# A change to a kernel

A Trainium2 kernel in raw Bass. Each change is traced through the code before it is run; then its result is given, and at the end why.

## The inputs

From the reference program:

~~~python
D_MODEL = 1024
BATCH = 1
SEQ = 512
DEPTH = 2
CHUNK = 64
N_MIXERS = 4
RMS_EPS = 1e-6
A_HEADS = 16
A_HEAD_DIM = D_MODEL // A_HEADS
A_WIDTH = A_HEADS * A_HEAD_DIM
A_LEFT_CHUNKS = 8
A_BAND = (A_LEFT_CHUNKS + 1) * CHUNK
A_MAX_REL = 256
A_REL_SIZE = (CHUNK - 1) + A_MAX_REL + 1
SG_FF = 6 * D_MODEL
SG_HALF = SG_FF // 2
SG_GROUPS = 8
SG_WINDOW = 128
GLA_HEADS = 4
GLA_KEY_WIDTH = D_MODEL // 2
GLA_VALUE_WIDTH = D_MODEL
GLA_DK = GLA_KEY_WIDTH // GLA_HEADS
GLA_DV = GLA_VALUE_WIDTH // GLA_HEADS
GLA_GATE_RANK = 16
GLA_TAU = 16.0
GLA_IN_WIDTH = 2 * GLA_KEY_WIDTH + 2 * GLA_VALUE_WIDTH + GLA_GATE_RANK
SB_HEADS = 16
SB_HEAD_DIM = D_MODEL // SB_HEADS
SB_WIDTH = SB_HEADS * SB_HEAD_DIM
SB_BLOCK = 128
FFN_HIDDEN = 4 * D_MODEL
DEPTH_2 = 1
ATTN_WIDTH = 512
N_HEADS = 8
HEAD_DIM = 64
N_KV_GROUPS = 2
HEADS_PER_GROUP = N_HEADS // N_KV_GROUPS
KV_WIDTH = N_KV_GROUPS * HEAD_DIM
CMP_LEN = 32
CMP_STRIDE = 16
CMP_HIDDEN = 256
SEL_BLOCK = 64
SEL_TOPN = 16
def setup_inputs(seed=0):
    out = dict(first_inputs(seed))
    for name, value in second_inputs(seed + 1).items():
        if name != "x":
            out[name + "_2"] = value
    return out
def setup_inputs(seed=0):
    import zlib
    import numpy as np
    out = dict(_drawn_inputs(seed))
    spreads = {}
    factors = {'norm_mix': 3.529,
     'a_q_gain': 8.0,
     'a_k_gain': 8.0,
     'a_rel_bias': 3.118,
     'b_v_gain': 6.637,
     'b_b_s': 5.618,
     'b_ada_2': 8.0,
     'norm_g_2': 8.0,
     'q_norm_g_2': 8.0,
     'k_cmp_norm_g_2': 21.679,
     'k_slc_norm_g_2': 8.0,
     'k_win_norm_g_2': 8.0,
     'cmp_pos_k_2': 8.0,
     'cmp_pos_v_2': 8.0,
     'cmp_w1_k_2': 6.278,
     'cmp_w2_k_2': 6.613,
     'ssm_a_re_2': 64.0,
     'ssm_a_im_2': 64.0,
     'ssm_log_dt_2': 64.0,
     'ssm_b_re_2': 64.0,
     'ssm_b_im_2': 64.0,
     'ssm_c_re_2': 64.0,
     'ssm_c_im_2': 64.0,
     'glu_w_2': 3.521,
     'glu_b_2': 200.0}
    for name, (base, spread) in spreads.items():
        noise = np.random.default_rng([zlib.crc32(name.encode()), seed]).standard_normal(out[name].shape)
        drawn = base * np.exp(spread * noise) if base else spread * noise
        out[name] = __import__('jax').numpy.asarray(drawn.astype(out[name].dtype))
    for name, factor in factors.items():
        out[name] = (out[name] * factor).astype(out[name].dtype)
    return out
~~~

## The kernel

This version passes the check below. Parts that the changes do not touch are left out, as marked.

~~~python
import concourse.bass as bass
from concourse import mybir
from concourse.alu_op_type import AluOpType as ALU
from contextlib import ExitStack
import math
F32 = mybir.dt.float32
F32R = mybir.dt.float32r
ACT = mybir.ActivationFunctionType
AX = mybir.AxisListType
P = 128
T = 512
D = 1024
KT = D // P
TT = T // P
# ... lines 15 to 18 left out
N_AOUT = 4
# ... lines 20 to 22 left out
QUARTERS = 4
CHUNKS = 3
# ... lines 25 to 39 left out
S_HOUT = S_HGLU + 1
N_SLABS = S_HOUT + 4
# ... lines 42 to 47 stand in the diff
CMP_N, CMP_PAD = 31, 32
G_ALL, CH, ST, L = 32, 16, 64, 8
NCH = T // L
GB = 8
# ... lines 52 to 54 left out
def program(nc, I, out):
    ctx = ExitStack()
    with ctx:
        sems = {}
        def sem(name):
            if name not in sems:
                sems[name] = ctx.enter_context(nc.semaphore(name))
            return sems[name]
        def sb(name, shape, dt=F32):
            return ctx.enter_context(nc.sbuf_tensor(name, shape, dt))
        ARENA = nc.sbuf_base + 31 & ~31
        placed = [0]
        def at(name, offset, shape, dt=F32):
            size = 4 * math.prod(shape[1:])
            assert ARENA + offset + size <= nc.sbuf_usable_end, (name, offset, size)
            return nc.alloc_sbuf_tensor_at(name, shape, dt, offset=ARENA + offset)
        def seq(name, shape, dt=F32):
            o = placed[0]
            placed[0] += 4 * math.prod(shape[1:]) + 31 & ~31
            return at(name, o, shape, dt)
        K = 1024
        placed[0] = 109 * K
        xT = seq("xT", [P, KT, T])
# ... lines 78 to 84 left out
        mod_s = seq("mod_s", [P, 16])
        norm_g = seq("norm_g", [P, 5, KT])
        mod_a = seq("mod_a", [P, KT])
        ident = seq("ident", [P, P])
        ones = seq("ones", [P, P])
        eps = seq("eps", [P, 1])
        rstd = seq("rstd", [P, 32])
# ... lines 92 to 120 stand in the diff
        b_ws = at("b_ws", 80 * K, [P, SG_GROUPS, P])
        b_bs = at("b_bs", 84 * K, [P, SG_GROUPS, P])
# ... lines 123 to 126 left out
        uT = at("uT", 16 * K, [P, 4, T])
        hq = at("hq", 24 * K, [P, 4, T])
# ... lines 129 to 138 stand in the diff
        h_kn = at("h_kn", 64 * K, [P, TT, 256])
        h_kr = at("h_kr", 68 * K, [P, TT, 256])
# ... lines 141 to 150 left out
        h_flag = seq("h_flag", [P, TT])
# ... lines 152 to 178 left out
        U = at("U", 24 * K, [NCH, G_ALL, L * CH])
        UT = at("UT", 40 * K, [P, G_ALL, NCH])
# ... lines 181 to 210 left out
        ps = [ctx.enter_context(nc.psum_tensor(f"ps{b}", [P, 512], F32)) for b in range(8)]
        block = ctx.enter_context(nc.Block())
        class Count:
# ... lines 214 to 218 left out
            def add(self, name, n=1):
                self.at[name] = self.at.get(name, 0) + n
                return self(name)
            def base(self, name):
                return self.at.get(name, 0)
            def loop(self, eng, turns, turn):
                self.turn, before = turn, dict(self.at)
                with eng.Fori(0, turns) as reg:
                    self.reg = reg
                    yield reg
                for name, n in self.at.items():
                    assert n - before.get(name, 0) == turn.get(name, 0), (name, n - before.get(name, 0), turn.get(name, 0))
                    self.at[name] = before.get(name, 0) + turns * turn.get(name, 0)
                self.reg, self.turn = None, {}
        def ps_of(c):
            return ps[c.base("bank") % 8]
        def wait(eng, name, value):
            if not isinstance(value, int) or value > 0:
                eng.wait_ge(sem(name), value)
        A_WALK = [("p", 0), ("p", 1), ("x", 0), ("p", 2), ("x", 1), ("p", 3), ("x", 2), ("v", 0), ("x", 3), ("v", 1)]
        UNITS_A = [(h, it) for h in range(A_HEADS) for it in range(TT)]
        UNITS_H = [(i, g, it, br) for i in range(4) for g in range(H_GROUPS) for it in range(TT) for br in range(N_BR)]
        NUA, NUH = len(UNITS_A), len(UNITS_H)
        @block.sync
# ... lines 243 to 248 stand in the diff
                for s in range(2):
                    sp.wait_ge(sem("lo_done"), i * 2 + (s - 1))
                    sp.dma_start(w_raw[:, s, :], I["slabs"][i * 2 + s]).then_inc(sem(f"raw_in{s}"), 16)
            for m in range(KT):
                sp.wait_ge(sem("x_final"), m + 1)
                sp.dma_start(out[:, m, :], xT[:, m, :]).then_inc(sem("stored"), 16)
            sp.wait_ge(sem("stored"), 16 * KT)
        @block.gpsimd
        def _(gp):
            for s in range(2):
                gp.dma_start(cond[:, s, :], I["c"][s:s + 1, :].to_broadcast([P, D])).then_inc(sem("c_in"), 16)
            gp.memset(ones[:], 1.0).then_inc(sem("ones_set"), 1)
# ... lines 261 to 270 stand in the diff
                    gp.wait_ge(sem("s_done"), TT * (h - 2))
                gp.dma_start(a_bias[:, h % 3, :], I["a_bias"][h]).then_inc(sem(f"bias_in{h % 3}"), 16)
                ada(16 + 2 * h, 18 + 2 * h)
            with gp.Fori(0, ADA_TILES // 2) as i:
                for s in range(2):
                    gp.wait_ge(sem("ada_used"), i * 2 + (ADA_TILES + s - 1))
                    gp.dma_start(ada_raw[:, s, :], I["ada"][i * 2 + (ADA_TILES + s)]).then_inc(sem(f"ada_in{s}"), 16)
# ... lines 278 to 282 left out
                    gp.wait_ge(sem("ada_used"), i * 2 + (2 * ADA_TILES + s - 1))
                    gp.dma_start(ada_raw[:, s, :], I["ada"][i * 2 + (2 * ADA_TILES + s)]).then_inc(sem(f"ada_in{s}"), 16)
            gp.wait_ge(sem("ada_used"), N_ADA)
# ... lines 286 to 301 left out
        def _(pe):
            c = Count()
            mm = nc.tensor.matmul
            def bank(full=False):
                wait(pe, "acc_free", c("bank", -7))
                b = ps_of(c)
                c.add("bank")
                return b
            def three(o, w, x, start, stop, weights_move=False):
                for n, (a, b) in enumerate(((0, 0), (0, 1), (1, 0))):
                    l, r = (x[a], w[b]) if weights_move else (w[a], x[b])
                    last = mm(o, l, r, start=start and n == 0, stop=stop and n == 2)
                return last
            def slab_t(x, nk=KT, tiles=2, ready=None, first=True, final=True, after=None, banks=None, n=T):
                s = c.base("slab") % 2
                wait(pe, "lo_done", c("slab", 1))
                for m in range(tiles):
                    b = banks[m] if banks else bank()
# ... lines 320 to 325 stand in the diff
                    last.then_inc(sem("slab_used" if m == tiles - 1 else "acc_full"), 1)
                    if after:
                        after(m)
                if ready:
                    c.add(ready[1], nk)
                c.add("slab")
            def tile_of(hi, lo):
                return (lambda k: hi[:, k, :]), (lambda k: lo[:, k, :])
            H = tile_of(h_hi, h_lo)
            def panel_natural():
                bs = [bank() for _ in range(TT)]
                for half in range(2):
                    s = c.base("slab") % 2
                    wait(pe, "lo_done", c("slab", 1))
                    for t in range(TT):
# ... lines 341 to 346 stand in the diff
                            last.then_inc(sem("slab_used"), 1)
# ... lines 348 to 366 stand in the diff
                    w = a.shape[0]
# ... lines 368 to 413 stand in the diff
                else:
                    pe.wait_ge(sem("qn_done"), p + 1)
                    for b in range(4):
                        transposes([a_qn[:, p % 2, t, b * P:(b + 1) * P] for t in range(TT)], "xp_full")
            pe.wait_ge(sem("acc_free"), c("bank"))
            def score_a(u):
                h, it = u
                r = slice(HD * (h % 2), HD * (h % 2) + HD)
                return a_qT[r, h // 2, it * P:(it + 1) * P], a_kT[r, h // 2, 0:P * (it + 1)], P * (it + 1)
            attention(UNITS_A, score_a, lambda u, j: a_v[:, j, u[0] * HD:(u[0] + 1) * HD], "")
            pe.wait_ge(sem("o_done"), NUA)
# ... lines 425 to 435 stand in the diff
            for ch in range(CHUNKS):
                for s in range(4):
                    def mix(m):
                        gm = KT * ch + 2 * s + m
                        if gm == 0:
                            pe.wait_ge(sem("bv_scaled"), TT)
                        b = bank()
                        for t in range(TT):
# ... lines 444 to 454 stand in the diff
            b = bank()
            for t in range(TT):
                for k in range(KT):
                    last = three(b[:, t * 24:(t + 1) * 24], (wg_hi[:, k, :], wg_lo[:, k, :]),
                                 (h_hi[:, k, t * P:(t + 1) * P], h_lo[:, k, t * P:(t + 1) * P]), k == 0, k == KT - 1, weights_move=True)
            last.then_inc(sem("gates_full"), 1)
# ... lines 461 to 478 left out
            for kind in range(2):
                for g in range(H_GROUPS):
                    for m in range(2):
                        col = (kind * 2 + g) * HD
                        last = mm(b[0:CMP_PAD, col:col + HD], hdn[:, kind, m, g * CMP_PAD:(g + 1) * CMP_PAD], w2c[:, kind, m, :],
# ... lines 484 to 487 left out
            pe.wait_ge(sem("acc_free"), c("bank"))
            def score_h(u):
                i, g, it, br = u
# ... lines 491 to 494 left out
            def value_h(u, j):
                i, g, it, br = u
# ... lines 497 to 509 left out
            for blk in range(NBLK):
# ... lines 511 to 514 left out
                for q in range(2):
                    b = bank()
                    for g in range(4):
                        last = mm(b[0:CH, g * P:(g + 1) * P], bbo[:, 4 * q + g, :], Hc[:, 4 * q + g, 0:L * CH], start=True, stop=True)
                    last.then_inc(sem("kt_full"), 1)
                pe.wait_ge(sem("gt_done"), 2 * (blk + 1))
                for q in range(2):
                    b = bank()
                    for g in range(GB):
                        last = mm(b[:, g * NCH:(g + 1) * NCH], Gt[:, g, q * P:(q + 1) * P], UT[:, blk * GB + g, :], start=True, stop=True)
# ... lines 525 to 528 left out
                for g in range(GB):
# ... lines 530 to 532 left out
                    last = mm(o1, Hs[:, g, CH:], t_b[:, g, 0:NCH - 1], start=False, stop=True)
# ... lines 534 to 547 left out
        def _(act):
            c = Count()
            A = nc.scalar.activation
            def split():
                n = c.base("split")
                if c.reg is None and n >= N_SLABS:
                    return
                s = n % 2
                act.wait_ge(sem(f"raw_in{s}"), (c("split", -s) if c.reg is None else c("split", -s)) * 8 + 16)
                wait(act, "slab_used", c("split", -1))
                A(w_hi[s][:], w_raw[:, s, :], ACT.Copy).then_inc(sem("hi_done"), 1)
                c.add("split")
            def full(m, tiles=2):
                if m == tiles - 1:
                    act.wait_ge(sem("slab_used"), c("slab", 1))
                else:
                    act.wait_ge(sem("acc_full"), c.add("full"))
                b = ps_of(c)
                c.add("bank")
                return b
            def skip_t(tiles=2):
                split()
                c.add("full", tiles - 1)
                c.add("bank", tiles)
                c.add("slab")
            def natural(use):
                split()
                c.add("slab")
                split()
# ... lines 577 to 589 stand in the diff
                        act.wait_ge(sem("npre"), (KT - 1) * (n - 1) + k + 1)
                    else:
                        act.wait_ge(sem("acc_free"), c("bank"))
                    A(h_hi[:, k, :], pre[:, k, :], ACT.Identity, bias=mod[:, shift + k:shift + k + 1]).then_inc(sem("nhi"), 1)
# ... lines 594 to 634 stand in the diff
            act.wait_ge(sem("c_in"), 32)
            for s in range(2):
# ... lines 637 to 650 stand in the diff
                    natural(None)
                else:
                    c.add("bank", 4)
            attention(UNITS_A, lambda u: P * (u[1] + 1), "")
            for i in range(KT):
# ... lines 656 to 663 stand in the diff
            for p in range(6):
                natural(lambda t, b: A(b_v[:, t, p * 512:(p + 1) * 512], b[:], ACT.Gelu).then_inc(sem("bv_done"), 1))
            act.wait_ge(sem("v_red"), 1)
            A(stat[:, 0:TT], stat[:, 0:TT], ACT.Sqrt, bias=eps[:], scale=1.0 / SG_HALF).then_inc(sem("v_std"), 1)
            for ch in range(CHUNKS):
                for s in range(4):
                    split()
                    for m in range(2):
                        b = full(m)
                        wait(act, "acc_free", c("bank", -1))
                        A(b_u[:], b[:], ACT.Gelu).then_inc(sem("bu_done"), 1)
                        c.add("bank")
# ... lines 676 to 683 stand in the diff
            def square_q(t, b):
                A(h_sq[:, t, :], b[:], ACT.Square).then_inc(sem("h_sq_done"), 1)
            natural(square_q)
            act.wait_ge(sem("h_red"), 1)
            A(rstd[:], stat[:], ACT.Sqrt, bias=eps[:], scale=1.0 / HD).then_inc(sem("h_std"), 1)
            act.wait_ge(sem("hq_done"), 1)
            def square_k(t, b):
                A(h_t1[:, t, :, :], b[:, 0:256].rearrange("p (a b) -> p a b", b=32), ACT.Square).then_inc(sem("h_sq_done"), 1)
# ... lines 692 to 737 left out
                    act.wait_ge(sem("acc_free"), c("bank", -2))
# ... lines 739 to 745 left out
        def _(dve):
            c = Count()
            V = nc.vector
            tt, ts_, stt, cp = V.tensor_tensor, V.tensor_scalar, V.scalar_tensor_tensor, V.tensor_copy
            def step(ins, *more):
                for i in (ins, *more):
                    i.then_inc(sem("dve_step"), 1)
                    c.add("step")
                dve.wait_ge(sem("dve_step"), c("step"))
            def split():
                n = c.base("split")
                if c.reg is None and n >= N_SLABS:
                    return
                s = n % 2
                dve.wait_ge(sem("hi_done"), c("split", 1))
                tt(w_lo[s][:], w_raw[:, s, :], w_hi[s][:].bitcast(F32), ALU.subtract).then_inc(sem("lo_done"), 1)
                c.add("split")
            def full(m, tiles=2):
                if m == tiles - 1:
                    dve.wait_ge(sem("slab_used"), c("slab", 1))
                else:
                    dve.wait_ge(sem("acc_full"), c.add("full"))
                b = ps_of(c)
                c.add("bank")
                return b
            def free(ins, n=1):
                ins.then_inc(sem("acc_free"), n)
# ... lines 773 to 794 stand in the diff
            def natural(use):
                split()
                c.add("slab")
                split()
# ... lines 799 to 809 stand in the diff
                    ts_(diag[:, t, :], ident[:], rstd[:, t:t + 1], None, ALU.mult).then_inc(sem("ndiag"), 1)
                dve.wait_ge(sem("nbc"), n)
                b = ps_of(c)
                c.add("bank")
                for k in range(KT):
                    ins = stt(pre[:, k, :], xT[:, k, :], mod_a[:, k:k + 1], b[:], ALU.mult, ALU.mult)
                    if k < KT - 1:
                        ins.then_inc(sem("npre"), 1)
                    else:
                        free(ins)
                for k in range(KT):
# ... lines 821 to 847 stand in the diff
                            o = 2 * s + m
                            b = full(m)
                            dve.wait_ge(sem("relu_done"), c("hid", o + 1))
                            if o >= 2:
                                dve.wait_ge(sem("hid_lo_done"), c("hid", o - 1))
                            free(stt(relu2[:, o % 2, :], b[:], 0.0, relu[:, o % 2, :], ALU.max, ALU.mult))
# ... lines 854 to 863 stand in the diff
            dve.wait_ge(sem("consts_in"), 96)
            dve.wait_ge(sem("ones_set"), 2)
# ... lines 866 to 871 stand in the diff
                    banks = {}
                    natural(lambda t, b: banks.setdefault(t, b))
                    dve.wait_ge(sem("a_sq_done"), TT * (p + 1))
                    V.tensor_reduce(stat[:], a_sq[:].rearrange("p t (h d) -> p (t h) d", d=HD), AX.X, ALU.add).then_inc(sem("a_red"), 1)
# ... lines 876 to 890 left out
            def mask_a(u):
                h, it = u
                if it == 0:
                    dve.wait_ge(sem(f"bias_in{h % 3}"), 16 * (h // 3 + 1))
                return a_bias[:, h % 3, P * (TT - 1 - it):T]
# ... lines 896 to 904 stand in the diff
                tt(h_lo[:, i, :], ps_of(c)[:], h_hi[:, i, :].bitcast(F32), ALU.subtract).then_inc(sem("xo_lo"), 1)
# ... lines 906 to 912 stand in the diff
            dve.wait_ge(sem("bws_in"), 32)
            V.memset(b_ws[HD:P, :, 0:HD], 0.0).then_inc(sem("bws_masked"), 1)
            for p in range(6):
                def sq(t, b):
                    dve.wait_ge(sem("bv_done"), TT * p + t + 1)
                    v = b_v[:, t, p * 512:(p + 1) * 512]
                    free(V.tensor_tensor_reduce(out=b[:], in0=v, in1=v, scale=1.0, scalar=0.0, op0=ALU.mult, op1=ALU.add,
                                                accum_out=vss[:, t, p:p + 1]))
# ... lines 921 to 927 left out
            for ch in range(CHUNKS):
                for s in range(4):
                    split()
                    for m in range(2):
# ... lines 932 to 936 left out
                        if gm:
                            dve.wait_ge(sem("g_lo_done"), gm)
                        stt(b_vm[:].rearrange("p (n i) -> p n i", i=P), b[:].rearrange("p (n i) -> p n i", i=P), bv_g[:, gm:gm + 1],
# ... lines 940 to 942 left out
                        free(tt(b_vm[:], b_vm[:], b_u[:], ALU.mult), 2)
# ... lines 944 to 950 stand in the diff
            N_SMALL = 17
            banks = {}
            natural(lambda t, b: banks.setdefault(t, b))
            dve.wait_ge(sem("h_sq_done"), TT)
            V.tensor_reduce(stat[:], h_sq[:].rearrange("p t (h d) -> p (t h) d", d=HD), AX.X, ALU.add).then_inc(sem("h_red"), 1)
# ... lines 956 to 1062 left out
            def mask_h(u):
                i, g, it, br = u
                return h_cmask[:, it, :] if br == 0 else h_mask[:, P * (TT - 1 - it):T]
            def combine_h(u, unit):
# ... lines 1067 to 1076 stand in the diff
                    dve.wait_ge(sem("ho_done"), u)
                    ins = stt(o, p_, w, o, ALU.mult, ALU.add)
                ins.then_inc(sem("ho_done"), 1)
            attention(UNITS_H, lambda u: CMP_PAD if u[3] == 0 else P * (u[2] + 1), mask_h, combine_h, "h")
# ... lines 1081 to 1090 left out
            p_ = {k: v[:] for k, v in par.items()}
# ... lines 1092 to 1275 left out
def kernel(**inputs):
# ... lines 1277 to 1281 left out
    def natural(w):
        K, N = w.shape
        return w.reshape(K // 512, 4, 128, N // 512, 512).transpose(3, 0, 2, 1, 4).reshape(-1, 128, SLAB)
    def transposed(w):
        K, N = w.shape
# ... lines 1287 to 1289 left out
    def ffn(l):
        up = np.split(transposed(a["ffn_w1"][l]), QUARTERS)
        return [x for pair in zip(up, down(a["ffn_w2"][l], QUARTERS)) for x in pair]
# ... lines 1293 to 1309 left out
    col = lambda v: v.reshape(-1, 128).T
    ada = lambda m: m.T.reshape(-1, 128, D)
    A = {"slabs": slabs, "ada": np.concatenate([ada(a["ada_w"][0]), ada(a["ada_w"][1]), ada(a["w_ada_2"][0])]),
         "xT": a["x"][0].T.reshape(KT, 128, T).transpose(1, 0, 2), "ident": np.eye(128),
         "norm_g": np.stack([col(a["norm_mix"][0]), col(a["norm_ffn"][0]), col(a["norm_mix"][1]), col(a["norm_ffn"][1]),
                             col(a["norm_g_2"][0])], 1),
         "mod_b": np.concatenate([col(a["ada_b"][0]), col(a["ada_b"][1]), col(a["b_ada_2"][0])], 1),
         "aqk_g": np.stack([np.tile(a["a_q_gain"][0], 2), np.tile(a["a_k_gain"][0], 2)], 1),
         "bv_g": col(a["b_v_gain"][0]), "c": np.concatenate([a["c"], a["c_2"]])}
    p, y = np.arange(128)[:, None], np.arange(T)[None, :]
    bias = a["a_rel_bias"][0][:, np.clip(p - y + 384, -63, 256) + 63]
# ... lines 1321 to 1325 left out
    tiles = lambda m: m.reshape(TT, 128, -1).transpose(1, 0, 2)
    A["h_cmask"] = tiles(np.where(np.arange(CMP_PAD)[None, :] * 16 + 31 <= t[:, None], 0.0, -BIG))
    A["h_cmask"][:, :, CMP_N] = -BIG
    A["h_flag"] = tiles((t >= 31)[:, None])[:, :, 0]
# ... lines 1330 to 1355 left out
    arrays, I = {}, {}
# ... lines 1357 to 1359 left out
        I[name] = nc.dram_tensor(f"in_{name}", v.shape, F32, kind="ExternalInput").ap()
# ... lines 1361 to 1365 left out
~~~

## The check

Each version is built for the chip and then run in the instruction-level simulator with its race detector on. The run must end, and the outputs must be finite and agree with the reference within bounds. A version can fail by a data race, a semaphore race, a deadlock, NaN or inf, wrong values, a read of memory that it has not written, or a refusal by the build. The simulator fills memory that was never written with NaN and refuses most reads of bytes that still belong to an earlier tile.

## Change 1, to the kernel above

~~~diff
--- before.py
+++ after.py
@@ -42,6 +42,7 @@
 ADA_TILES = 48
 ADA2_TILES = 24
 N_ADA = 2 * ADA_TILES + ADA2_TILES
+ADA_FIRST = 12
 A_HEADS, HD = 16, 64
 SG_HALF, SG_GROUPS = 3072, 8
 H_HEADS, H_GROUPS, N_BR = 8, 2, 3
@@ -92,29 +93,30 @@
         stat = seq("stat", [P, 32])
         aqk_g = seq("aqk_g", [P, 2])
         bv_g = seq("bv_g", [P, SG_HALF // P])
-        neg_max = seq("neg_max", [P, 4])
-        row_sum = seq("row_sum", [P, 4])
-        row_inv = seq("row_inv", [P, 4])
+        neg_max = seq("neg_max", [P, 8])
+        row_sum = seq("row_sum", [P, 8])
+        row_inv = seq("row_inv", [P, 8])
         vss = seq("vss", [P, TT, 6])
         ada_raw = at("ada_raw", 93 * K, [P, 2, D])
         cond = at("cond", 101 * K, [P, 2, D])
-        sq_x = at("sq_x", 0, [P, KT, T])
+        ada_first = at("ada_first", 44 * K, [P, ADA_FIRST, D])
+        sq_x = at("sq_x", 40 * K, [P, 2, T])
         diag = at("diag", 16 * K, [P, TT, P])
         pre = at("pre", 18 * K, [P, KT, T])
         hid_hi = at("hid_hi", 0, [P, KT, T], F32R)
         hid_lo = at("hid_lo", 16 * K, [P, KT, T], F32R)
-        relu = at("relu", 34 * K, [P, 2, T])
-        relu2 = at("relu2", 38 * K, [P, 2, T])
+        relu = at("relu", 32 * K, [P, 2, T])
+        relu2 = at("relu2", 36 * K, [P, 2, T])
         a_qT = at("a_qT", 0, [P, A_HEADS // 2, T])
         a_kT = at("a_kT", 16 * K, [P, A_HEADS // 2, T])
         a_v = at("a_v", 32 * K, [P, TT, D])
         a_qn = at("a_qn", 48 * K, [P, 2, TT, 512])
         a_sq = at("a_sq", 64 * K, [P, TT, 512])
-        a_o = at("a_o", 72 * K, [P, TT, D])
+        a_o = at("a_o", 76 * K, [P, TT, D])
         a_bias = at("a_bias", 48 * K, [P, 3, T])
-        a_s = at("a_s", 54 * K, [P, 2, T])
-        a_p = at("a_p", 58 * K, [P, 3, T])
-        a_pt = at("a_pt", 64 * K, [P, 3, T])
+        a_s = at("a_s", 54 * K, [P, 3, T])
+        a_p = at("a_p", 60 * K, [P, 4, T])
+        a_pt = at("a_pt", 68 * K, [P, 3, T])
         b_v = at("b_v", 0, [P, TT, SG_HALF])
         g_hi = at("g_hi", 48 * K, [P, KT, T], F32R)
         g_lo = at("g_lo", 64 * K, [P, KT, T], F32R)
@@ -129,10 +131,10 @@
         hqr = at("hqr", 32 * K, [P, 4, T])
         hk = at("hk", 40 * K, [P, 2, T])
         hv = at("hv", 44 * K, [P, TT, 256])
-        h_p = at("h_p", 48 * K, [P, 3, T])
-        h_pt = at("h_pt", 54 * K, [P, 3, T])
-        h_s = at("h_s", 60 * K, [P, 2, T])
-        h_o = at("h_o", 64 * K, [P, TT, 512])
+        h_p = at("h_p", 48 * K, [P, 4, T])
+        h_pt = at("h_pt", 56 * K, [P, 3, T])
+        h_s = at("h_s", 62 * K, [P, 3, T])
+        h_o = at("h_o", 72 * K, [P, TT, 512])
         h_qn = at("h_qn", 48 * K, [P, TT, 512])
         h_sq = at("h_sq", 56 * K, [P, TT, 512])
         h_qr = at("h_qr", 56 * K, [P, TT, 512])
@@ -243,6 +245,10 @@
         def _(sp):
             for name, tile in (("xT", xT), ("ident", ident), ("norm_g", norm_g), ("mod_b", mod_b), ("aqk_g", aqk_g), ("bv_g", bv_g)):
                 sp.dma_start(tile[:], I[name]).then_inc(sem("consts_in"), 16)
+            q = ADA_FIRST // 4
+            for i in range(4):
+                sp.dma_start(ada_first[:, q * i:q * (i + 1), :], I["ada"][q * i:q * (i + 1)].rearrange("k p d -> p k d"))\
+                  .then_inc(sem(f"first_in{i}"), 16)
             for s in range(2):
                 sp.dma_start(w_raw[:, s, :], I["slabs"][s]).then_inc(sem(f"raw_in{s}"), 16)
             with sp.Fori(1, N_SLABS // 2) as i:
@@ -261,10 +267,10 @@
             gp.memset(eps[:], EPS).then_inc(sem("ones_set"), 1)
             def ada(k0, k1):
                 for k in range(k0, k1):
-                    if k >= 2:
+                    if k >= ADA_FIRST + 2:
                         gp.wait_ge(sem("ada_used"), k - 1)
                     gp.dma_start(ada_raw[:, k % 2, :], I["ada"][k]).then_inc(sem(f"ada_in{k % 2}"), 16)
-            ada(0, 16)
+            ada(ADA_FIRST, 16)
             gp.wait_ge(sem("acc_free"), 40)
             for h in range(A_HEADS):
                 if h >= 3:
@@ -320,6 +326,8 @@
                     for k in range(nk):
                         if ready and m == 0:
                             pe.wait_ge(sem(ready[0]), c(ready[1], k + 1))
+                        if x is H and c.reg is None:
+                            h_ready(k)
                         cols = slice((k * tiles + m) * P, (k * tiles + m + 1) * P)
                         last = three(b[:, 0:n], (w_hi[s][:, cols], w_lo[s][:, cols]), (x[0](k), x[1](k)),
                                      first and k == 0, final and k == nk - 1)
@@ -341,6 +349,7 @@
                         ts = slice(t * P, (t + 1) * P)
                         for kk in range(4):
                             k, cols = 4 * half + kk, slice(kk * 512, (kk + 1) * 512)
+                            h_ready(k)
                             last = three(bs[t][:], (w_hi[s][:, cols], w_lo[s][:, cols]), (h_hi[:, k, ts], h_lo[:, k, ts]),
                                          k == 0, k == KT - 1, weights_move=True)
                         if t == TT - 1:
@@ -348,19 +357,38 @@
                         elif half:
                             last.then_inc(sem("acc_full"), 1)
                     c.add("slab")
-            def norm():
-                pe.wait_ge(sem("nsq"), KT * c.add("norm"))
-                b = bank()
+            def sums(k):
+                if k == 0:
+                    c.add("norm")
+                    norm_bank[0] = bank()
+                pe.wait_ge(sem("nsq"), KT * (c.base("norm") - 1) + k + 1)
                 for t in range(TT):
-                    for k in range(KT):
-                        last = mm(b[:, t:t + 1], sq_x[:, k, t * P:(t + 1) * P], ones[:, 0:1], start=k == 0, stop=k == KT - 1)
+                    last = mm(norm_bank[0][:, t:t + 1], sq_x[:, k % 2, t * P:(t + 1) * P], ones[:, 0:1], start=k == 0 and t == 0,
+                              stop=k == KT - 1, skip_group_check=True)
                 last.then_inc(sem("nsum"), 1)
+            norm_bank = [None]
+            def spread():
                 pe.wait_ge(sem("ndiag"), TT * c("norm"))
                 b = bank()
                 for t in range(TT):
                     last = mm(b[:, t * P:(t + 1) * P], ones[:], diag[:, t, :], start=True, stop=True)
                 last.then_inc(sem("nbc"), 1)
-                pe.wait_ge(sem("nlo"), KT * c("norm"))
+                h_base[0] = KT * (c.base("norm") - 1)
+                h_seen[0] = 0
+            h_base, h_seen = [0], [0]
+            def h_ready(k):
+                if h_seen[0] <= k:
+                    pe.wait_ge(sem("nlo"), h_base[0] + k + 1)
+                    h_seen[0] = k + 1
+            def down_and_sums(x, ready=None):
+                for s in range(4):
+                    def after(m, s=s):
+                        if 2 * s + m >= 2:
+                            sums(2 * s + m - 2)
+                    slab_t(x, ready=ready if s == 0 else None, after=after)
+                sums(KT - 2)
+                sums(KT - 1)
+                spread()
             def transposes(src, signal, parts=P):
                 b, col = bank(), 0
                 for a in src:
@@ -368,46 +396,56 @@
                     last = nc.tensor.transpose(b[0:a.shape[-1], col:col + w], a, ident[0:w, 0:w])
                     col += w
                 last.then_inc(sem(signal), 1)
-            def attention(units, score, value, pre):
+            def attention(units, score, value, pre, extra=lambda s: None):
                 U = len(units)
-                for s in range(U + 3):
+                for s in range(U + 4):
                     if s < U:
                         if s >= 3:
                             pe.wait_ge(sem(pre + "s_done"), s - 2)
                         q, k, n = score(units[s])
                         mm(ps[s % 3][:, 0:n], q, k, start=True, stop=True).then_inc(sem(pre + "s_full"), 1)
-                    u = s - 2
+                    u = s - 3
                     if 0 <= u < U:
                         pe.wait_ge(sem(pre + "p_ready"), u + 1)
-                        if u >= 3:
-                            pe.wait_ge(sem(pre + "pt_ready"), u - 2)
+                        if u >= 2:
+                            pe.wait_ge(sem(pre + "pt_ready"), u - 1)
                         n = score(units[u])[2]
-                        b, pt = ps[3 + u % 3], (a_p if pre == "" else h_p)
+                        b, pt = ps[3 + u % 2], (a_p if pre == "" else h_p)
                         for j in range(0, n, P):
                             w = min(P, n)
-                            last = nc.tensor.transpose(b[0:w, j:j + P], pt[:, u % 3, j:j + w], ident[:])
+                            last = nc.tensor.transpose(b[0:w, j:j + P], pt[:, u % 4, j:j + w], ident[:])
                         last.then_inc(sem(pre + "t_full"), 1)
-                    u = s - 3
+                    u = s - 4
                     if 0 <= u < U:
                         pe.wait_ge(sem(pre + "pt_ready"), u + 1)
                         if u >= 2:
                             pe.wait_ge(sem(pre + "o_done"), u - 1)
-                        b, n = ps[6 + u % 2], score(units[u])[2]
+                        n = score(units[u])[2]
                         pt, nb = (a_pt if pre == "" else h_pt), max(1, n // P)
                         for j in range(nb):
                             w = min(P, n)
-                            last = mm(b[:, 0:HD], pt[0:w, u % 3, j * P:(j + 1) * P], value(units[u], j), start=j == 0, stop=j == nb - 1)
+                            last = mm(ps[5 + u % 2][:, 0:HD], pt[0:w, u % 3, j * P:(j + 1) * P], value(units[u], j), start=j == 0, stop=j == nb - 1)
                         last.then_inc(sem(pre + "o_full"), 1)
-            def ffn():
-                turn = dict(slab=8, bank=16, hid=KT)
-                for _ in c.loop(pe, QUARTERS, turn):
+                    extra(s)
+            def ffn(norm_next=True):
+                turn, hid = dict(slab=8, bank=16, hid=KT), tile_of(hid_hi, hid_lo)
+                for _ in range(4):
+                    slab_t(H)
+                for s in range(4):
+                    slab_t(hid, ready=("hid_lo_done", "hid") if s == 0 else None)
+                for _ in c.loop(pe, QUARTERS - 2, turn):
                     for _ in range(4):
                         slab_t(H)
                     for s in range(4):
-                        slab_t(tile_of(hid_hi, hid_lo), ready=("hid_lo_done", "hid") if s == 0 else None)
+                        slab_t(hid, ready=("hid_lo_done", "hid") if s == 0 else None)
+                for _ in range(4):
+                    slab_t(H)
+                down_and_sums(hid, ready=("hid_lo_done", "hid"))
             pe.wait_ge(sem("consts_in"), 96)
             pe.wait_ge(sem("ones_set"), 2)
-            norm()
+            for k in range(KT):
+                sums(k)
+            spread()
             for kind, p in A_WALK:
                 if kind != "x":
                     panel_natural()
@@ -425,11 +463,8 @@
             for i in range(KT):
                 transposes([a_o[:, t, i * P:(i + 1) * P] for t in range(TT)], "xo_full")
             pe.wait_ge(sem("xo_lo"), KT)
-            for _ in range(N_AOUT):
-                slab_t(H)
-            norm()
+            down_and_sums(H)
             ffn()
-            norm()
             for _ in range(6):
                 panel_natural()
             pe.wait_ge(sem("bws_masked"), 1)
@@ -444,11 +479,12 @@
                             last = mm(b[:, t * P:(t + 1) * P], b_v[:, t, gm * P:(gm + 1) * P], b_ws[:, gm // 3, :], start=True, stop=True)
                         last.then_inc(sem("mix_full"), 1)
                     slab_t(H, after=mix)
-                for s in range(4):
-                    slab_t(tile_of(g_hi, g_lo), ready=("g_lo_done", "g") if s == 0 else None)
-            norm()
+                if ch < CHUNKS - 1:
+                    for s in range(4):
+                        slab_t(tile_of(g_hi, g_lo), ready=("g_lo_done", "g") if s == 0 else None)
+                else:
+                    down_and_sums(tile_of(g_hi, g_lo), ready=("g_lo_done", "g"))
             ffn()
-            norm()
             panel_natural()
             panel_natural()
             pe.wait_ge(sem("wg_split"), 1)
@@ -577,13 +613,28 @@
                 for t in range(TT):
                     use(t, full(t, TT)) if use else (c.add("bank"), c.add("full", t < TT - 1))
                 c.add("slab")
+            def square(k, frees):
+                if k == 0:
+                    c.add("norm")
+                wait(act, "acc_free", frees)
+                n = KT * (c.base("norm") - 1) + k
+                if n >= 2:
+                    act.wait_ge(sem("nsum"), n - 1)
+                A(sq_x[:, k % 2, :], xT[:, k, :], ACT.Square).then_inc(sem("nsq"), 1)
+            def down_and_squares():
+                frees = c.base("bank")
+                for s in range(4):
+                    split()
+                    square(2 * s, frees + 2 * s + 1)
+                    square(2 * s + 1, frees + 2 * s + 2)
+                    c.add("full")
+                    c.add("bank", 2)
+                    c.add("slab")
             def norm(shift):
-                n = c.add("norm")
-                wait(act, "acc_free", c("bank"))
-                for k in range(KT):
-                    A(sq_x[:, k, :], xT[:, k, :], ACT.Square).then_inc(sem("nsq"), 1)
-                act.wait_ge(sem("nsum"), n)
-                A(stat[:, 0:TT], ps_of(c)[:, 0:TT], ACT.Sqrt, bias=eps[:], scale=1.0 / D).then_inc(sem("nstd"), 1)
+                n = c.base("norm")
+                act.wait_ge(sem("nsum"), KT * n)
+                b = ps[(c.base("bank") - 5) % 8] if c.base("bank") else ps[0]
+                A(stat[:, 0:TT], b[:, 0:TT], ACT.Sqrt, bias=eps[:], scale=1.0 / D).then_inc(sem("nstd"), 1)
                 c.add("bank", 2)
                 for k in range(KT):
                     if k < KT - 1:
@@ -594,41 +645,43 @@
             def attention(units, width, pre):
                 U = len(units)
                 S, Pm, PT = (a_s, a_p, a_pt) if pre == "" else (h_s, h_p, h_pt)
-                for s in range(U + 2):
-                    if s < U:
-                        n = width(units[s])
-                        act.wait_ge(sem(pre + "s_done"), s + 1)
-                        if s >= 3:
-                            act.wait_ge(sem(pre + "t_full"), s - 2)
-                        if s >= 4:
-                            act.wait_ge(sem(pre + "inv_done"), s - 3)
-                        A(Pm[:, s % 3, 0:n], S[:, s % 2, 0:n], ACT.Exp, bias=neg_max[:, s % 4:s % 4 + 1], scale=-1.0,
-                          accum_out=row_sum[:, s % 4:s % 4 + 1]).then_inc(sem(pre + "p_ready"), 1)
-                    u = s - 2
+                for s in range(U + 3):
+                    u = s - 3
                     if 0 <= u < U:
                         n = width(units[u])
                         w = min(P, n)
                         act.wait_ge(sem(pre + "t_full"), u + 1)
                         if u >= 3:
                             act.wait_ge(sem(pre + "o_full"), u - 2)
-                        A(PT[0:w, u % 3, 0:max(P, n)], ps[3 + u % 3][0:w, 0:max(P, n)], ACT.Copy).then_inc(sem(pre + "pt_ready"), 1)
+                        A(PT[0:w, u % 3, 0:max(P, n)], ps[3 + u % 2][0:w, 0:max(P, n)], ACT.Copy).then_inc(sem(pre + "pt_ready"), 1)
+                    if s < U:
+                        n = width(units[s])
+                        act.wait_ge(sem(pre + "s_done"), s + 1)
+                        if s >= 4:
+                            act.wait_ge(sem(pre + "t_full"), s - 3)
+                        if s >= 8:
+                            act.wait_ge(sem(pre + "inv_done"), s - 7)
+                        A(Pm[:, s % 4, 0:n], S[:, s % 3, 0:n], ACT.Exp, bias=neg_max[:, s % 8:s % 8 + 1], scale=-1.0,
+                          accum_out=row_sum[:, s % 8:s % 8 + 1]).then_inc(sem(pre + "p_ready"), 1)
             def ffn():
-                turn = dict(slab=8, split=8, bank=16, full=8, hid=KT, used=8)
-                for _ in c.loop(act, QUARTERS, turn):
-                    for s in range(4):
-                        split()
-                        for m in range(2):
-                            g = 2 * s + m
-                            b = full(m)
-                            A(relu[:, g % 2, :], b[:], ACT.Relu).then_inc(sem("relu_done"), 1)
-                            if g:
-                                high(g - 1, 1)
-                        c.add("slab")
-                    high(KT - 1, 0)
-                    for s in range(4):
-                        skip_t()
-                    c.add("hid", KT)
-                    c.add("used", 8)
+                turn = dict(slab=8, split=8, bank=16, full=8)
+                for part in range(3):
+                    for _ in (c.loop(act, QUARTERS - 2, turn) if part == 1 else range(1)):
+                        for s in range(4):
+                            split()
+                            for m in range(2):
+                                g = 2 * s + m
+                                b = full(m)
+                                A(relu[:, g % 2, :], b[:], ACT.Relu).then_inc(sem("relu_done"), 1)
+                                if g:
+                                    high(g - 1, 1)
+                            c.add("slab")
+                        high(KT - 1, 0)
+                        if part < 2:
+                            for s in range(4):
+                                skip_t()
+                        else:
+                            down_and_squares()
             def high(g, behind):
                 act.wait_ge(sem("acc_free"), c("bank", -behind))
                 A(hid_hi[:, g, :], relu2[:, g % 2, :], ACT.Copy).then_inc(sem("hid_hi_done"), 1)
@@ -637,14 +690,16 @@
                 A(cond[:, s, :], cond[:, s, :], ACT.Silu).then_inc(sem("cond_done"), 1)
             act.wait_ge(sem("consts_in"), 96)
             act.wait_ge(sem("ones_set"), 2)
+            for k in range(KT):
+                square(k, 0)
             split()
             norm(0)
             for kind, p in A_WALK:
                 if kind == "p":
-                    def square(t, b):
+                    def square_a(t, b):
                         wait(act, "a_red", p)
                         A(a_sq[:, t, :], b[:], ACT.Square).then_inc(sem("a_sq_done"), 1)
-                    natural(square)
+                    natural(square_a)
                     act.wait_ge(sem("a_red"), p + 1)
                     A(rstd[:], stat[:], ACT.Sqrt, bias=eps[:], scale=1.0 / HD).then_inc(sem("a_std"), 1)
                 elif kind == "v":
@@ -656,8 +711,7 @@
                 act.wait_ge(sem("xo_full"), i + 1)
                 A(h_hi[:, i, :], ps_of(c)[:], ACT.Copy).then_inc(sem("xo_hi"), 1)
                 c.add("bank")
-            for _ in range(N_AOUT):
-                skip_t()
+            down_and_squares()
             norm(24)
             ffn()
             norm(48)
@@ -676,8 +730,11 @@
                         act.wait_ge(sem("acc_free"), c("bank"))
                         A(g_hi[:, 2 * s + m, :], b_vm[:], ACT.Copy).then_inc(sem("g_hi_done"), 1)
                     c.add("slab")
-                for _ in range(4):
-                    skip_t()
+                if ch < CHUNKS - 1:
+                    for _ in range(4):
+                        skip_t()
+                else:
+                    down_and_squares()
             norm(72)
             ffn()
             norm(96)
@@ -773,22 +830,33 @@
             def freed():
                 dve.wait_ge(sem("acc_free"), c("bank"))
             def ada(n, which):
-                k0, first = c.base("ada"), c("ada")
-                for o in range(n):
-                    s = (k0 + o) % 2
-                    dve.wait_ge(sem(f"ada_in{s}"), c("ada", -s) * 8 + 16)
-                    V.tensor_tensor_reduce(out=ada_raw[:, s, :], in0=ada_raw[:, s, :], in1=cond[:, which, :], scale=1.0,
-                                           scalar=0.0, op0=ALU.mult, op1=ALU.add, accum_out=mod_s[:, o:o + 1]).then_inc(sem("ada_used"), 1)
+                for _ in range(n):
+                    o, s = c.base("ada") - ada_base[0], c.base("ada") % 2
+                    first = c.reg is None and c.base("ada") < ADA_FIRST
+                    if first:
+                        dve.wait_ge(sem(f"first_in{c.base('ada') * 4 // ADA_FIRST}"), 16)
+                    else:
+                        dve.wait_ge(sem(f"ada_in{s}"), c("ada", -s - ADA_FIRST) * 8 + 16)
+                    w = ada_first[:, c.base("ada"), :] if first else ada_raw[:, s, :]
+                    V.tensor_tensor_reduce(out=w, in0=w, in1=cond[:, which, :], scale=1.0, scalar=0.0, op0=ALU.mult, op1=ALU.add,
+                                           accum_out=mod_s[:, o:o + 1]).then_inc(sem("ada_used"), 1)
                     c.add("ada")
+            ada_base = [0]
+            def ada_put():
+                n, first = c.base("ada") - ada_base[0], c("ada", ada_base[0] - c.base("ada"))
                 dve.wait_ge(sem("ada_used"), c("ada"))
                 tt(mod[:, bass.ds(first, n)], mod_s[:, 0:n], mod_b[:, bass.ds(first, n)], ALU.add).then_inc(sem("mod_done"), 1)
                 c.add("mod")
                 dve.wait_ge(sem("mod_done"), c("mod"))
-            def residual(g):
+                ada_base[0] = c.base("ada")
+            def residual(g, extra=lambda s: None, norm_next=False):
                 for s in range(4):
                     split()
+                    extra(s)
                     for m in range(2):
                         o = 2 * s + m
+                        if norm_next and o == 3:
+                            c.add("bank")
                         b = full(m)
                         free(stt(xT[:, o, :], b[:], mod[:, g + o:g + o + 1], xT[:, o, :], ALU.mult, ALU.add))
                     c.add("slab")
@@ -799,11 +867,10 @@
                 for t in range(TT):
                     use(t, full(t, TT))
                 c.add("slab")
-            def norm(i, shift, gather=None):
+            def norm(i, shift):
                 n = c.add("norm")
                 step(stt(mod_a[:], mod[:, shift + 8:shift + 16], 1.0, norm_g[:, i, :], ALU.add, ALU.mult))
                 dve.wait_ge(sem("nstd"), n)
-                c.add("bank")
                 free(V.reciprocal(rstd[:, 0:TT], stat[:, 0:TT]))
                 freed()
                 for t in range(TT):
@@ -821,27 +888,33 @@
                     dve.wait_ge(sem("nhi"), KT * (n - 1) + k + 1)
                     stt(h_lo[:, k, :], pre[:, k, :], mod[:, shift + k:shift + k + 1], h_hi[:, k, :].bitcast(F32), ALU.add, ALU.subtract)\
                         .then_inc(sem("nlo"), 1)
-            def attention(units, width, mask, combine, pre):
+            def attention(units, width, mask, combine, pre, extra=lambda s: None):
                 U = len(units)
                 S = a_s if pre == "" else h_s
-                for s in range(U + 3):
+                for s in range(U + 4):
                     if s < U:
                         n = width(units[s])
                         dve.wait_ge(sem(pre + "s_full"), s + 1)
-                        if s >= 2:
-                            dve.wait_ge(sem(pre + "p_ready"), s - 1)
-                        V.tensor_tensor_reduce(out=S[:, s % 2, 0:n], in0=ps[s % 3][:, 0:n], in1=mask(units[s]), scale=-1.0,
-                                               scalar=3e38, op0=ALU.add, op1=ALU.min, accum_out=neg_max[:, s % 4:s % 4 + 1])\
+                        if s >= 3:
+                            dve.wait_ge(sem(pre + "p_ready"), s - 2)
+                        V.tensor_tensor_reduce(out=S[:, s % 3, 0:n], in0=ps[s % 3][:, 0:n], in1=mask(units[s]), scale=-1.0,
+                                               scalar=3e38, op0=ALU.add, op1=ALU.min, accum_out=neg_max[:, s % 8:s % 8 + 1])\
                          .then_inc(sem(pre + "s_done"), 1)
-                    u = s - 3
+                    extra(s)
+                    u = s - 4
                     if 0 <= u < U:
                         dve.wait_ge(sem(pre + "p_ready"), u + 1)
-                        V.reciprocal(row_inv[:, u % 4:u % 4 + 1], row_sum[:, u % 4:u % 4 + 1]).then_inc(sem(pre + "inv_done"), 1)
+                        V.reciprocal(row_inv[:, u % 8:u % 8 + 1], row_sum[:, u % 8:u % 8 + 1]).then_inc(sem(pre + "inv_done"), 1)
                         dve.wait_ge(sem(pre + "inv_done"), u + 1)
                         combine(u, units[u])
             def ffn(g, tiles, which):
                 turn = dict(slab=8, split=8, bank=16, full=8, hid=KT, ada=tiles, mod=1)
-                for _ in c.loop(dve, QUARTERS, turn):
+                share = [(tiles * (s + 1)) // 8 - tiles * s // 8 for s in range(8)]
+                for part in range(3):
+                    ada_base[0] = c.base("ada")
+                    for _ in (c.loop(dve, QUARTERS - 2, turn) if part == 1 else range(1)):
+                        quarter(g, share, which, part == 2)
+            def quarter(g, share, which, last):
                     for s in range(4):
                         split()
                         for m in range(2):
@@ -854,10 +927,11 @@
                             if o:
                                 low(o - 1)
                         c.add("slab")
+                        ada(share[s], which)
                     low(KT - 1)
                     c.add("hid", KT)
-                    ada(tiles, which)
-                    residual(g)
+                    residual(g, lambda s: ada(share[4 + s], which), last)
+                    ada_put()
             def low(o):
                 dve.wait_ge(sem("hid_hi_done"), c("hid", o + 1))
                 tt(hid_lo[:, o, :], relu2[:, o % 2, :], hid_hi[:, o, :].bitcast(F32), ALU.subtract).then_inc(sem("hid_lo_done"), 1)
@@ -866,6 +940,8 @@
             dve.wait_ge(sem("cond_done"), 2)
             split()
             ada(16, 0)
+            ada_put()
+            c.add("bank")
             norm(0, 0)
             for kind, p in A_WALK:
                 if kind == "p":
@@ -896,9 +972,11 @@
             def combine_a(u, unit):
                 h, it = unit
                 dve.wait_ge(sem("o_full"), u + 1)
-                ts_(a_o[:, it, h * HD:(h + 1) * HD], ps[6 + u % 2][:, 0:HD], row_inv[:, u % 4:u % 4 + 1], None, ALU.mult).then_inc(sem("o_done"), 1)
-                if it == TT - 1:
-                    ada(2, 0)
+                ts_(a_o[:, it, h * HD:(h + 1) * HD], ps[5 + u % 2][:, 0:HD], row_inv[:, u % 8:u % 8 + 1], None, ALU.mult).then_inc(sem("o_done"), 1)
+                if it % 2:
+                    ada(1, 0)
+                if it == TT - 1 and h % 4 == 3:
+                    ada_put()
             attention(UNITS_A, lambda u: P * (u[1] + 1), mask_a, combine_a, "")
             for i in range(KT):
                 dve.wait_ge(sem("xo_hi"), i + 1)
@@ -906,7 +984,7 @@
                 dve.wait_ge(sem("xo_lo"), i + 1)
                 free(V.engine_nop())
                 c.add("bank")
-            residual(16)
+            residual(16, norm_next=True)
             norm(1, 24)
             ffn(40, 12, 0)
             norm(2, 48)
@@ -944,7 +1022,7 @@
                         dve.wait_ge(sem("g_hi_done"), gm + 1)
                         tt(g_lo[:, 2 * s + m, :], b_vm[:], g_hi[:, 2 * s + m, :].bitcast(F32), ALU.subtract).then_inc(sem("g_lo_done"), 1)
                     c.add("slab")
-                residual(64)
+                residual(64, norm_next=ch == CHUNKS - 1)
             norm(3, 72)
             ffn(88, 6, 1)
             norm(4, 96)
@@ -1067,10 +1145,10 @@
                 i, g, it, br = unit
                 hp = 2 * i + g
                 w = wbr[:, u % 4:u % 4 + 1]
-                step(stt(w, row_inv[:, u % 4:u % 4 + 1], h_flag[:, it:it + 1] if br == 0 else 1.0,
+                step(stt(w, row_inv[:, u % 8:u % 8 + 1], h_flag[:, it:it + 1] if br == 0 else 1.0,
                          h_gts[:, it, N_BR * hp + br:N_BR * hp + br + 1], ALU.mult, ALU.mult))
                 dve.wait_ge(sem("ho_full"), u + 1)
-                o, p_ = h_o[:, it, hp * HD:(hp + 1) * HD], ps[6 + u % 2][:, 0:HD]
+                o, p_ = h_o[:, it, hp * HD:(hp + 1) * HD], ps[5 + u % 2][:, 0:HD]
                 if br == 0:
                     ins = ts_(o, p_, w, None, ALU.mult)
                 else:
~~~

### Trace

1. Hunks in order.
   - `ADA_FIRST = 12`.
   - Stat rings `neg_max`, `row_sum`, `row_inv` go to 8 columns. `ada_first` is new; `sq_x` shrinks to 2 slots at 40K; `relu`/`relu2`, `a_o`, `a_s`, `a_p`, `a_pt`, `h_p`, `h_pt`, `h_s`, `h_o` move or grow.
   - SP loads `ada_first` under `first_in0..3`; Pool starts at tile 12.
   - PE: `h_ready`, per-k `sums`, `spread`, `down_and_sums`; attention deepened by one stage with banks 3-4 and 5-6; `ffn` peels its first and last quarters.
   - ACT: `square`, `down_and_squares`, new `norm`, attention order, peeled `ffn`.
   - DVE: `ada`/`ada_put`, an extra bank at `o == 3`, attention, `quarter`, `combine_a`, `combine_h`.

2. Space. The rings grow from 16 to 32 bytes, and `seq` already rounded 16 up to 32, so nothing after them shifts. `ada_first` is 12 x 4K at 44K, ending at 92K below `ada_raw` at 93K. `a_o` covers 76-92K, `a_s` 54-60, `a_p` 60-68, `a_pt` 68-74: disjoint from each other and from `a_bias` (48-54). In the FFN, hid 0-32, `relu` 32-36, `relu2` 36-40 and `sq_x` 40-44 are disjoint.

3. Who writes `ada_first`? Four DMAs of 3 tiles each. DVE waits `first_in{k*4//12}` = k//3, at 16, one DMA per semaphore. Its 44-92K is shared with `a_qn`, `a_sq` and `a_v`, all written after norm 0, hence after DVE's `ada(16, 0)`. The partition is dim 0 of the destination; the rearrange is on the DRAM side.

4. `ada_in` counts. k=12: (12-0-12)*8+16 = 16. k=13: (13-1-12)*8+16 = 16. k=14: 32. Pool issues 12 and 13 freely, and 14 after `ada_used` >= 13, which means tile 12 is consumed. Slots and counts agree. In the FFN, turns of 12 or 6 tiles keep the parity; shares sum to 12 and 6; `ada_base` is reset before each part and `mod_s` columns stay below 12.

5. Can Pool and DVE now deadlock over the bias? Bias h follows tile k=15+2h, which waits for `ada_used` >= 14+2h, so tile 13+2h must be consumed. Tile 16+j is used at unit 2j+1, so j=2h-3 gives unit 4h-5, at DVE step 4h-1. `mask_a` needs bias h at step 4h. For h=2: tile 17 at unit 3, step 7, needed at step 8. One step of margin is enough. Slot reuse remains held by `s_done`. `ada_put` after h=3, 7, 11, 15 writes 8 columns each, 16 to 47.

6. Norm banks. Let B be the count before the down projection. PE order: D0=B, D1, D2=B+2, then `sums(0)` takes N=B+3, D3=B+4, D7=B+8, spread=B+9. DVE adds one bank at `o == 3`, so D3 is read from B+4. ACT has counted only the eight, so `base-5` = B+3. For the first norm it uses `ps[0]` and DVE adds one bank explicitly. All agree.

7. N is freed out of order: can the count free its slot too soon? D7 needs `acc_free` >= B+1, which is D0. Spread needs B+2. The next owner of N's slot is B+11, whose threshold B+4 is met by D3 alone. But PE passed `ndiag` in `spread` before that, and `ndiag` follows DVE's wait on `nstd`, which ACT raised on its read of N. The order holds without the count.

8. Accumulation flags. Four columns share the bank; only k=0,t=0 has `start`. By the Trainium skill's PSUM page, that clears the bank's bits, so t=1..3 at k=0 overwrite, and later k add. Columns are disjoint. The other matmuls in between write other banks. The values are sound.

9. `sq_x` ring: the n-th square waits `nsum` >= n-1, so the matmuls of n-2 have completed. At k=2 of the second norm, n=10, `nsum` >= 9, raised by `sums(0)`. `sums(k)` waits `nsq` for k+1. Square o waits for D_o's free, hence for the new `xT[:, o]`. In chunk 2 `sq_x` lies in `b_v`; all its mix reads precede the down slabs on PE.

10. Progress in `down_and_sums`. After D2 PE needs square 0, which needs only D0 freed and split 1. Square 2 needs D2 and `sums(0)`; square 3 needs D3 and `sums(1)`, issued right after D3. Splits precede both squares in each turn, so slab s+1 is ready. At s=3 the two trailing sums come after D7. No cycle. Deferred `h_ready` waits cover every k in the first `panel_natural` or FFN quarter; the loop body runs after that.

11. Does `relu` at 32K meet `pre[:, 7]` (32-34K)? The first Relu waits for an H result, for which PE waited on all eight `nlo`, after DVE's and ACT's reads of `pre`. The next `pre` writes follow the whole down projection. `hid_lo` over `diag` is ordered through the same chain.

12. Attention rings. Score bank s%3: `s_done` >= s-2. S slot: `p_ready` >= s-2. Pm slot s%4: `t_full` >= s-3, unit s-4. Transpose bank u%2: `pt_ready` >= u-1. PT u%3: `o_full` >= u-2. Output bank u%2: `o_done` >= u-1. `row_sum` s%8: `inv_done` >= s-7; `neg_max` is covered by `p_ready`. All release exactly the previous owner.

13. Cycle check at middle step s: PE's value for s-4 needs ACT's copy s-4, preceded by exp s-2, which needs DVE score s-2, preceded by the combine of s-7, from PE step s-3. The output bank needs the combine of s-6, whose value was issued at s-2. Every wait points back. The last trip: ACT ends at U+2 with u=U-1, PE and DVE at U+3.

14. Loop counts. PE: slab 8, bank 16, hid 8. ACT: full 4+4, with `hid` and `used` no longer added in the body or listed in its turn. DVE: ada 12 or 6, mod 1. Two turns plus two peeled quarters make four. The extra bank occurs only in the last, outside the loop, so the builder's assertion is met.

15. The H branch. `h_s` (62-68) now lies over `h_kn` (64-68), where `h_o` lay before. Only DVE reads and writes `h_kn`, its last reads of it are in a `step`, whose wait on `dve_step` covers them, and DVE writes `h_s` after that wait. `h_o` at 72-80K may meet tensors placed in the left-out lines; the printed code shows none, apart from earlier phases. `wbr` keeps u%4; `row_inv` is read at u%8 as written.

16. Weighing: no printed access lacks an order or a writer. The riskiest is N, freed late in a counted ring, closed by `pe.wait_ge(sem("ndiag"), TT * c("norm"))`. What remains is the unseen users of 72-80K. The forecast is a pass.

Verdict before the run: it passes the check (chance of passing: 84 in 100).

### Result

The version passed the check.

## Why change 1 passed

A near version failed with a data race:

~~~text
PsumBankConflict: PSUM bank conflict (core 0): PE WRITE(ps5) and the earlier DVE READ(ps5) both use PSUM bank 5, partitions 0-31, and nothing orders them: the earlier instruction is DVE instruction #132 and engine PE is only synchronized with DVE instructions through #128.
[cut]
~~~

From that version to this one:

~~~diff
--- before.py
+++ after.py
@@ -419,11 +419,11 @@
                     if 0 <= u < U:
                         pe.wait_ge(sem(pre + "pt_ready"), u + 1)
-                        if u >= 8:
-                            pe.wait_ge(sem(pre + "o_done"), u - 7)
-                        col, n = HD * (u % 8), score(units[u])[2]
+                        if u >= 2:
+                            pe.wait_ge(sem(pre + "o_done"), u - 1)
+                        n = score(units[u])[2]
                         pt, nb = (a_pt if pre == "" else h_pt), max(1, n // P)
                         for j in range(nb):
                             w = min(P, n)
-                            last = mm(ps[5][:, col:col + HD], pt[0:w, u % 3, j * P:(j + 1) * P], value(units[u], j), start=j == 0, stop=j == nb - 1)
+                            last = mm(ps[5 + u % 2][:, 0:HD], pt[0:w, u % 3, j * P:(j + 1) * P], value(units[u], j), start=j == 0, stop=j == nb - 1)
                         last.then_inc(sem(pre + "o_full"), 1)
                     extra(s)
@@ -973,5 +973,5 @@
                 h, it = unit
                 dve.wait_ge(sem("o_full"), u + 1)
-                ts_(a_o[:, it, h * HD:(h + 1) * HD], ps[5][:, HD * (u % 8):HD * (u % 8) + HD], row_inv[:, u % 8:u % 8 + 1], None, ALU.mult).then_inc(sem("o_done"), 1)
+                ts_(a_o[:, it, h * HD:(h + 1) * HD], ps[5 + u % 2][:, 0:HD], row_inv[:, u % 8:u % 8 + 1], None, ALU.mult).then_inc(sem("o_done"), 1)
                 if it % 2:
                     ada(1, 0)
@@ -1149,5 +1149,5 @@
                          h_gts[:, it, N_BR * hp + br:N_BR * hp + br + 1], ALU.mult, ALU.mult))
                 dve.wait_ge(sem("ho_full"), u + 1)
-                o, p_ = h_o[:, it, hp * HD:(hp + 1) * HD], ps[5][:, HD * (u % 8):HD * (u % 8) + HD]
+                o, p_ = h_o[:, it, hp * HD:(hp + 1) * HD], ps[5 + u % 2][:, 0:HD]
                 if br == 0:
                     ins = ts_(o, p_, w, None, ALU.mult)
~~~

The place most easily broken is the PSUM bank that PE fills with the output product while DVE still reads another unit's product. The passing lines write `ps[5 + u % 2][:, 0:HD]` only after `if u >= 2:` / `pe.wait_ge(sem(pre + "o_done"), u - 1)`. Units u and u-1 use different banks. Unit u-2, the bank's previous owner, has been read, because `o_done` rises on the DVE read itself, in `combine_a` and under `ho_done` in `combine_h`.

The near version put eight units in 64-column strips of `ps[5]` and waited only `o_done >= u - 7`. The columns were disjoint, but that wait alone left up to seven earlier units of the same bank unread; the chain of step 13 orders the reads through unit u-3, so the reads of units u-2 and u-1 were left unordered. The message shows a PE write and an earlier DVE read of bank 5, partitions 0-31, with PE synchronized through DVE #128 and the read at #132. It names no source line; `combine_a`'s read of `ps[5]` is the likely one.

The rule that decides is in the message, and the Trainium skill's PSUM page agrees: two engines in one bank and quadrant collide even at disjoint columns. The kernel before the change was protected by `ps[6 + u % 2]` with the same `u - 1` wait.

On a chip. No chip run of this version is shown, and a pass in the simulator leaves that open.

The trace in hindsight. The forecast was right. Step 12 decided it: "Output bank u%2: `o_done` >= u-1" gives unit u-2, the bank's previous owner, done before the write. Step 13 shows that this wait points back: the combine of s-6 belongs to a value issued at PE step s-2. The banks of step 6 (B+3 for the sums, B+4 for D3, B+9 for the spread) recount correctly, as does the step 5 margin: tile 17, unit 3, step 7.

Step 15 rested partly on left-out lines for users of 72-80K; the pass settles that no such clash was met. Step 16 ranked the sums bank as riskiest; the near run broke at the output bank instead.

To carry over. When a change moves the banks of a PE-to-DVE ring, check that the wait releases every unread unit in that bank and quadrant; disjoint columns do not separate the engines.
